# A change to a kernel

A Trainium2 kernel in raw Bass. Each change is traced through the code before it is run; then its result is given, and at the end why.

## The inputs

From the reference program:

~~~python
D_MODEL = 1024
BATCH = 1
SEQ = 256
DEPTH = 2
CTX_LEN = 256
GRID_W = 64
N_BRANCH = 4
BRANCH_W = D_MODEL // 2
RET_HEADS = 4
RET_DH = BRANCH_W // RET_HEADS
RET_CHUNK = 128
SC_KERNEL = 3
CF_KERNEL = 31
ATT_HEADS = 8
ATT_KV_HEADS = 2
ATT_DH = BRANCH_W // ATT_HEADS
ATT_KV_W = ATT_KV_HEADS * ATT_DH
ATT_BLOCK = 128
WINDOW = 128
ROPE_BASE = 10000.0
ROPE_AXIS_FREQS = ATT_DH // 4
EPS = 1e-6
NEG_INF = -1e30
IN_NAMES = ('ret_q', 'ret_k', 'ret_v', 'ret_z',
            'sc_b', 'sc_c', 'sc_x', 'sc_z',
            'cf_glu', 'cf_z',
            'att_q', 'att_k', 'att_v', 'att_z',
            'merge_gates')
IN_SIZES = (BRANCH_W, BRANCH_W, BRANCH_W, BRANCH_W,
            BRANCH_W, BRANCH_W, BRANCH_W, BRANCH_W,
            2 * BRANCH_W, BRANCH_W,
            BRANCH_W, ATT_KV_W, ATT_KV_W, BRANCH_W,
            N_BRANCH * D_MODEL)
IN_TOTAL = sum(IN_SIZES)
N_MIXERS = 2
N_A = (DEPTH + 1) // 2
N_B = DEPTH // 2
D_RNN = D_MODEL
RG_BLOCKS = 4
def setup_inputs(seed=0):
    out = dict(first_inputs(seed))
    for name, value in second_inputs(seed + 1).items():
        if name != "x":
            out[name + "_2"] = value
    return out
def setup_inputs(seed=0):
    import zlib
    import numpy as np
    out = dict(_drawn_inputs(seed))
    spreads = {}
    factors = {'cf_conv_b': 6.894,
     'cf_ln_b': 8.0,
     'att_sink': 8.0,
     'ffn_conv_b_2': 7.082,
     'rg_conv_b_2': 4.303,
     'rg_ba_2': 48.635,
     'rg_bx_2': 22.341,
     'gla_b_alpha_2': 8.0}
    for name, (base, spread) in spreads.items():
        noise = np.random.default_rng([zlib.crc32(name.encode()), seed]).standard_normal(out[name].shape)
        drawn = base * np.exp(spread * noise) if base else spread * noise
        out[name] = jnp.asarray(drawn.astype(out[name].dtype))
    for name, factor in factors.items():
        out[name] = (out[name] * factor).astype(out[name].dtype)
    return out
~~~

## The kernel

This version passes the check below. Parts that the changes do not touch are left out, as marked.

~~~python
from contextlib import ExitStack
import numpy as np
import concourse.bass as bass
from concourse import mybir
F32 = mybir.dt.float32
F32R = mybir.dt.float32r
ACT = mybir.ActivationFunctionType
ALU = mybir.AluOpType
AX_X = mybir.AxisListType.X
P = 128
D = 1024
KT = D // P
S = 256
ST = S // P
BW = 512
BT = BW // P
HEADS = 4
ATT_DH = 64
ATT_SCALE = ATT_DH ** -0.5
K_SCALE = 128 ** -0.5
SC_K, CF_K, FF_K, RG_K = 3, 31, 3, 4
PAD = CF_K // 2
D_FF = 2816
FT = D_FF // P
GLA_H = 4
GLA_DK = 128
# ... lines 27 to 34 stand in the diff
              cf_a=4096, cf_g=4608, cf_z=5120, att_q=5632, att_kv=6144, att_z=6400, gates=6912)
BRANCHES = dict(ret=0, sc=1, cf=2, att=3)
MERGE_ORDER = ("sc", "ret", "att", "cf")
PARAMS = dict(norm_w=2 * 8, gn_w=2 * 4, sc_w=2 * 4 * SC_K, cf_w=2 * 4 * CF_K, cf_b=2 * 4, ln_w=2 * 4, ln_b=2 * 4,
              sink=2 * 8, b_mod=2 * 24, fin_w=8, decay=16, lam=8, c_vec=24,
              ada_b=2 * 48, norm_g=2 * 4 * 8, ff_w=2 * FF_K * 44, ff_b=2 * 44,
              rg_w=RG_K * 8, rg_b=8, rg_ba=8, rg_bx=8, gla_b=4, gla_g=2, gla_z=8 * 16)
TABLES = dict(ident=P, ones=P, turn=P, cos=S, sin=S, ahead=2 * S, behind=2 * S, q_pos=2 * S, k_pos=4,
              band=2 * P, eps=1)
LATE = 8 * P
def offsets(sizes):
    at, out = 0, {}
    for name, n in sizes.items():
        out[name] = (at, n)
        at += n
    return out, at
# ... lines 51 to 55 left out
    def does(self, *names):
        self.n += 1
        for name in names:
            assert name not in self.now, name
            self.now[name] = self.n
        return self.sem, 1
# ... lines 62 to 65 left out
def program(nc, io, counts):
    ctx = ExitStack()
    with ctx:
# ... lines 69 to 93 left out
        h_hi, h_lo = (sbuf(n, KT * 2 * S, F32R)[:].rearrange("p (t s) -> p t s", t=KT) for n in ("h_hi", "h_lo"))
        w_hi, w_lo = ([sbuf(f"{n}{i}", KT * P, F32R)[:].rearrange("p (t n) -> p t n", t=KT) for i in range(PARTS)]
# ... lines 96 to 151 left out
        def rows(at, n):
            c = (4096 if at in ("rg", "post rg", "n3 0") else 14576) + 2 * P * (n % 2)
# ... lines 154 to 162 left out
        gv = carve(13312, ST, D)
# ... lines 164 to 168 left out
        def ff_part(h, n):
            if n >= 2 * KT:
                return (ff_hi if h is h_hi else ff_lo)[:, n - 2 * KT, :]
# ... lines 172 to 198 left out
        stream, w_units, unit_of = [], [], {}
# ... lines 200 to 204 left out
        def split_cols(name, tiles, w, c0, run):
            for j, tile in enumerate(tiles):
                unit_of[tile] = len(w_units)
                w_units.append((len(stream), j, run))
            cols(name, w, c0)
        def section(l, name, i, run):
            tiles = (f"att_k {l}", f"att_v {l}") if name == "att_kv" else [f"{name} {l}.{2 * i + j}" for j in range(2)]
            split_cols(f"w {name} {l}.{i}", tiles, io["w_in"][l], IN_COL[name] + 256 * i, run)
        def split_until(tile):
            i = unit_of[tile]
            u = i
            for v in range(i + 1, min(i + AHEAD + 1, len(w_units))):
# ... lines 217 to 219 left out
        mod_at = {"start": [("mod", 0, i) for i in range(8)],
                  "n1 1": [("ada", 1, i) for i in range(5, 8)],
                  "fin": [("ada", 1, i) for i in range(8, 11)],
                  "n2 0": [("ada", 1, i) for i in range(11, 14)],
                  "rg": [("ada", 1, i) for i in range(14, 19)],
                  "post rg": [("ada", 1, i) for i in range(19, 22)],
                  "n3 0": [("ada", 1, i) for i in range(22, 24)]}
        pairs = KT // 2 * len(MERGE_ORDER)
        mods = [("mod", 0, i) for i in range(8, 12)] + [("mod", 1, i) for i in range(12)]
        adas = [("ada", 0, i) for i in range(24)] + [("ada", 1, i) for i in range(5)]
        merge_mods = [[[]] + [[mods[p], adas[p]] for p in range(pairs - 2)] + [mods[pairs - 2:]],
                      [[]] + [[m] for m in adas[pairs - 2:]]]
        acc_order = [m for layer in merge_mods for pair in layer for m in pair]
        def mod_slabs(at):
            for kind, l, i in mod_at[at]:
                cols(f"w {kind} {l}.{i}", io["w_mod" if kind == "mod" else "ada_w_2"][l], 256 * i)
        mod_slabs("start")
        for l in range(2):
# ... lines 238 to 246 stand in the diff
            for a in ("ret_q", "ret_k", "ret_v", "att_q"):
                for i in range(2):
                    section(l, a, i, run)
            section(l, "att_kv", 0, run)
            for i in range(2):
                section(l, "sc_b", i, run)
                section(l, "sc_z", i, run)
            run = f"merge {l}"
            for a in ("ret_z", "att_z", "cf_z"):
                for i in range(2):
                    section(l, a, i, run)
            for b in MERGE_ORDER:
                for i in range(4):
                    split_cols(f"w gate {l}.{b}.{i}", [f"gate {l}.{b}.{2 * i + j}" for j in range(2)], io["w_in"][l],
                               IN_COL["gates"] + D * BRANCHES[b] + 256 * i, run)
                    split_cols(f"w branch {l}.{b}.{i}", [f"br {l}.{b}.{2 * i + j}" for j in range(2)],
                               io["w_branch"][l, BRANCHES[b]], 256 * i, run)
            for i in range(4):
                split_cols(f"w out {l}.{i}", [f"out {l}.{2 * i + j}" for j in range(2)], io["w_out"][l], 256 * i, run)
        def ffn_slabs(l):
            for i in range(11):
# ... lines 268 to 274 stand in the diff
                for k0 in range(0, FT, 8):
                    n = min(8, FT - k0)
                    for j in range(2):
                        unit_of[f"down {l}.{c}.{k0}.{j}"] = len(w_units)
                        w_units.append((len(stream), j, f"ffn {l}"))
                    stream.append((f"w down {l}.{c}.{k0}", down[:, k0:k0 + n, 256 * c:256 * c + 256], (n, 256)))
        mod_slabs("fin")
        def rg_slab(nm, i):
            split_cols(f"w {nm} {i}", [f"{nm} {2 * i + j}" for j in range(2)], io["rg_w_in_2"][0],
# ... lines 284 to 290 stand in the diff
            stream.append((f"w rg{n}", io[f"rg_w{n}_2"][0].rearrange("g (t p) n -> p (g t) n", p=P), (8, 256)))
        for i in range(1, 4):
            rg_slab("rgg", i)
        mod_slabs("rg")
        for i in range(4):
            split_cols(f"w rgo {i}", [f"y rg.{2 * i + j}" for j in range(2)], io["rg_w_out_2"][0], 256 * i, "rgo")
        mod_slabs("post rg")
        ffn_slabs(0)
        for n, c0, k in (("q", 0, 2), ("k", 512, 2), ("v", 1024, 4), ("r", 2048, 4)):
            for i in range(k):
                split_cols(f"w gla{n} {i}", [f"gla{n} {2 * i + j}" for j in range(2)], io["gla_w_in_2"][0],
                           c0 + 256 * i, "gla")
        for i in range(4):
            split_cols(f"w glao {i}", [f"y gla.{2 * i + j}" for j in range(2)], io["gla_w_out_2"][0], 256 * i, "gla")
        ffn_slabs(1)
        def mod_turns(at, n):
# ... lines 307 to 328 left out
        def _(pe):
# ... lines 330 to 334 left out
            def open_bank(name):
                n = state_["bank"]
                state_["bank"] += 1
                bank_at[name] = n
                if n >= BANKS:
                    pe.wait_ge(*emptied(order[n - BANKS]))
                order.append(name)
                return psum[n % BANKS]
            order = []
            def tile(name, w, c0, rhs, n, free=None):
                out = open_bank(name)
# ... lines 346 to 349 left out
            def unit(name):
                u = unit_of[name]
                pe.wait_ge(*scalar.did(f"hi {u}"))
                pe.wait_ge(*vector.did(f"lo {u}"))
                return w_hi[u % PARTS], w_lo[u % PARTS], f"used unit {u}"
            def part(h, s0):
                return lambda k, n: h[:, k, s0:s0 + n]
            def three_products(out, ws, k, hi, lo, start, stop):
                pe.matmul(out, ws[0][:, k, :], hi, start=start, stop=False)
                pe.matmul(out, ws[0][:, k, :], lo, start=False, stop=False)
                return pe.matmul(out, ws[1][:, k, :], hi, start=False, stop=stop)
            def both_parts(name):
                def ready(k):
                    pe.wait_ge(*scalar.did(f"hi {name}.{k}"))
                    pe.wait_ge(*vector.did(f"lo {name}.{k}"))
                return ready
            def project(name, n, hi=part(h_hi, 0), lo=part(h_lo, 0), ready=None, tiles=KT):
                w = unit(name)
                out = open_bank(name)
                for k in range(tiles):
                    if ready:
# ... lines 371 to 376 stand in the diff
                for t in range(tiles):
                    m = pe.transpose(out[:, P * t:P * t + P], src[:, P * t:P * t + P], ident)
                m.then_inc(*tensor.does("filled turned " + name))
            def mod_contract(m):
                kind, l, i = m
                name = f"{kind} {l}.{i}"
                acc = acc_of(m)
                pe.wait_ge(*vector.did("acc " + name))
                out = open_bank("sum " + name)
                for j in range(2):
                    for c in range(2 if kind == "mod" else 1):
                        o = 2 * j + c if kind == "mod" else j
                        ins = pe.matmul(out[:, o:o + 1], acc[:, 2 * P * c + P * j:2 * P * c + P * j + P], ones[:, 0:1],
                                        start=True, stop=True)
                ins.then_inc(*tensor.does("filled sum " + name))
            def mod_step(at, n):
                todo = mod_at[at]
                name = "%s %d.%d" % todo[n] if n < len(todo) else "end " + at
                w = take("w " + name) if n < len(todo) else None
                out = open_bank("row " + name)
                if w is not None:
                    vecs = csil[:, :, 0:2] if todo[n][0] == "mod" else csil[:, :, 2:3]
# ... lines 399 to 401 left out
                for b in mod_turns(at, n):
                    kind, l, i = todo[b]
# ... lines 404 to 418 left out
            def sum_squares(name, n, tiles):
                out = open_bank(name)
                for k in range(tiles):
                    pe.wait_ge(*scalar.did(f"sq {name}.{k}"))
                    m = pe.matmul(out[:, 0:n], ones_pp, squares(name, k, n), start=k == 0, stop=k == tiles - 1)
                    m.then_inc(*tensor.does(f"summed {name}.{k}", *(["filled " + name] if k == tiles - 1 else [])))
                    yield
            def sum_all(name, n, tiles):
                for _ in sum_squares(name, n, tiles):
                    pass
            def squares(name, k, n):
                return act_t[k % 4][:, 0:n]
            pe.wait_ge(params_landed, 16)
            pe.wait_ge(*scalar.did("csil"))
            for l in range(2):
                nx = 2 * S if l == 0 else S
                groups = (0, 1) if l == 0 else (0,)
                if l == 0:
                    modulations("start", sum_squares("n1 0", 2 * S, KT))
# ... lines 438 to 449 stand in the diff
                    project(f"ret_k {l}.{n}", 2 * S)
                for n in range(BT):
                    project(f"ret_v {l}.{n}", 2 * S)
                    if n:
                        turn_tokens(f"ret_v {l}.{n - 1}", act_t[(n - 1) % 2], 2 * ST)
                for n in range(BT):
                    project(f"att_q {l}.{n}", nx)
                    if n == 0:
                        turn_tokens(f"ret_v {l}.{BT - 1}", act_t[(BT - 1) % 2], 2 * ST)
                project(f"att_k {l}", 2 * S)
                project(f"att_v {l}", 2 * S)
                for i in range(2):
                    for n in ("sc_b", "sc_z"):
                        for j in range(2):
                            project(f"{n} {l}.{2 * i + j}", nx)
                            if (n, i, j) == ("sc_b", 0, 0):
                                turn_tokens(f"att_v {l}", act_t[0], 2 * ST)
                for t in range(ST):
                    out = open_bank(f"kT {l}.{t}")
# ... lines 469 to 472 left out
                for t in range(BT + 1):
                    src = att_q[:, t, 0:S] if t < BT else att_k[:, 0:S]
                    pe.wait_ge(*scalar.did(f"att_q {l}.{t}" if t < BT else f"att_k {l}"))
                    out = open_bank(f"turn {l}.{t}")
# ... lines 477 to 479 left out
                for hd in range(HEADS):
                    out = open_bank(f"state {l}.{hd}")
# ... lines 482 to 488 left out
                def ret_scores(hd, g):
                    name = f"rs {l}.{hd}.{g}"
                    pe.wait_ge(*scalar.did(f"ret_q {l}.{hd}"))
                    out = open_bank(name)
# ... lines 493 to 496 left out
                def ret_out(hd, g):
# ... lines 498 to 500 left out
                    out = open_bank(name)
# ... lines 502 to 517 left out
                def att_scores(i):
                    g, t, q = att[i]
                    keys = 0 if g == 0 else S
                    for s in range(2):
# ... lines 522 to 524 left out
                        out = open_bank(name)
# ... lines 526 to 532 left out
                def att_turn(i):
                    g, t, q = att[i]
                    for s in range(2):
                        name = f"at {l}.{i}.{s}"
                        pe.wait_ge(*vector.did(f"att_p {l}.{i}.{s}"))
                        out = open_bank(name)
# ... lines 539 to 541 left out
                def att_out(i):
                    g, t, q = att[i]
                    name = f"ao {l}.{i}"
                    out = open_bank(name)
# ... lines 546 to 557 left out
                for i in range(len(att) + 2):
                    if i + 1 < len(att):
                        att_scores(i + 1)
                    if gate_of(i):
                        project("%s_z %d.%d" % gate_of(i), nx)
# ... lines 563 to 566 left out
                for hd in range(HEADS):
                    pe.wait_ge(*scalar.did(f"ret_o {l}.{hd}.{groups[-1]}"))
                    name = f"gm {l}.{hd}"
                    out = open_bank(name)
# ... lines 571 to 573 left out
                out = open_bank(name)
# ... lines 575 to 578 left out
                for n in range(2):
                    project(f"cf_z {l}.{n}", nx)
                for hd in range(HEADS):
                    name = f"gv {l}.{hd}"
                    pe.wait_ge(*scalar.did(f"sq {name}"))
                    pe.matmul(open_bank(name)[:, 0:nx], ones_pp, act_t[hd][:, 0:nx], start=True, stop=True)\
                        .then_inc(*tensor.does("filled " + name))
                for n in range(2, BT):
                    project(f"cf_z {l}.{n}", nx)
                sum_all(f"lv {l}", nx, BT)
                for b in MERGE_ORDER:
                    for i in range(4):
                        for m in pair_before(l, b, i):
                            mod_contract(m)
                        for j in range(2):
                            project(f"gate {l}.{b}.{2 * i + j}", nx)
                        for j in range(2):
                            project(f"br {l}.{b}.{2 * i + j}", nx, part(branch_hi, 0), part(branch_lo[b], 0),
                                    None if i or j else both_parts(f"br {l}.{b}"), BT)
                for m in merge_mods[l][-1]:
                    mod_contract(m)
                for n in range(KT):
                    project(f"out {l}.{n}", nx, part(h_hi, out_at(l)), part(h_lo, out_at(l)),
                            None if n else both_parts(f"merged {l}"))
            sum_all("fin", S, KT)
            modulations("fin")
            def ffn(l):
# ... lines 606 to 616 stand in the diff
                    for k0 in range(0, FT, 8):
                        for j in range(2):
                            parts = unit(f"down {l}.{c}.{k0}.{j}")
                            for k in range(k0, min(k0 + 8, FT)):
                                if c == 0 and j == 0:
                                    both_parts(f"ff {l}")(k)
                                m = three_products(outs[j][:, 0:S], parts, k - k0, ff_part(h_hi, k), ff_part(h_lo, k),
                                                   k == 0, k == FT - 1)
                            done = [f"filled y {tag}.{2 * c + j}"] if k == FT - 1 else []
                            m.then_inc(*tensor.does(parts[2], *done))
                    for j in range(2):
                        if c:
                            sum_y(tag, 2 * c - 2 + j)
                for j in range(2):
                    sum_y(tag, KT - 2 + j)
            post_bank = {}
            def sum_y(tag, k):
                if k == 0:
                    post_bank[tag] = open_bank(f"ys {tag}")
                pe.wait_ge(*scalar.did(f"y {tag}.{k}"))
                m = pe.matmul(post_bank[tag][:, 0:S], ones_pp, sq8[:, k, :], start=k == 0, stop=k == KT - 1)
# ... lines 638 to 652 stand in the diff
                slab = "w rga" if nm == "rga" else "w rgx"
                w = take(slab)
                for n in range(KT):
                    gblk, j = n // 2, n % 2
                    out = open_bank(f"{nm} {n}")
                    for i in range(2):
                        pe.wait_ge(*vector.did(f"xc {2 * gblk + i}"))
                        m = pe.matmul(out[:, 0:S], w[:, 2 * gblk + i, P * j:P * j + P], xc[:, 2 * gblk + i, :],
                                      start=i == 0, stop=i == 1)
                    m.then_inc(*tensor.does(f"filled {nm} {n}", *([f"used {slab}"] if n == KT - 1 else [])))
            for n in range(2, KT):
                project(f"rgg {n}", S)
            modulations("rg")
            block_out("rg", both_parts("rg"))
            modulations("post rg")
            ffn(0)
            sum_all("n2 1", S, KT)
            wz, wa = param("gla_z", KT), gla_a
            out = open_bank("gla z")
            for k in range(KT):
                both_parts("n2 1")(k)
                pe.matmul(out[0:16, 0:S], wz[:, k, :], h_hi[:, k, 0:S].bitcast(F32), start=k == 0, stop=False)
                m = pe.matmul(out[0:16, 0:S], wz[:, k, :], h_lo[:, k, 0:S].bitcast(F32), start=False, stop=k == KT - 1)
# ... lines 676 to 678 left out
            for hd in range(GLA_H):
                out = open_bank(f"alpha {hd}")
                pe.matmul(out[:, 0:S], wa[:, P * hd:P * hd + P], zT[0:16, :], start=True, stop=True)\
                    .then_inc(*tensor.does(f"filled alpha {hd}"))
            for nm in ("q", "k"):
                for n in range(GLA_H):
                    project(f"gla{nm} {n}", S)
            for n in range(KT):
                project(f"glav {n}", S)
# ... lines 688 to 690 left out
            for n in range(GLA_H * ST):
                hd, t = n // ST, n % ST
                sl = slice(S * hd + P * t, S * hd + P * t + P)
                for half in range(2):
# ... lines 695 to 698 left out
                    out = open_bank(name)
# ... lines 700 to 707 left out
                if t == 1:
                    out = open_bank(f"cross {hd}")
                    pe.matmul(out[:, 0:P], lv[:, 7, S * hd:S * hd + P], lv[:, 7, S * hd + P:S * hd + S],
                              start=True, stop=True).then_inc(*tensor.does(f"filled cross {hd}"))
                if n % 2 == 0:
                    project(f"glar {n // 2}", S)
            def head_squares(hd):
                out = open_bank(f"gs {hd}")
# ... lines 716 to 720 left out
            for hd in range(GLA_H):
# ... lines 722 to 724 left out
                for e in range(2):
                    name = f"go {2 * hd + e}"
                    out = open_bank(name)
# ... lines 728 to 734 left out
            for n in range(KT // 2, KT):
                project(f"glar {n}", S)
            block_out("gla", both_parts("gla"))
# ... lines 738 to 773 left out
        def _(act):
            def evacuate(name, dst, func=ACT.Copy, also=(), last=True, **kw):
                act.wait_ge(*tensor.did("filled " + name))
                names = list(also) + ([f"emptied {name}"] if last else [])
                src = bank(name)[0:dst.shape[0], 0:int(np.prod(dst.shape[1:]))]
                if len(dst.shape) == 3:
                    src = src.rearrange("p (a b) -> p a b", a=dst.shape[1])
                return nc.scalar.activation(dst, src, func, **kw)\
                    .then_inc(*scalar.does(*names))
            fed = dict(n=0)
            def split_to(last):
                while fed["n"] <= last:
                    u = fed["n"]
                    n, half, _ = w_units[u]
                    act.wait_ge(*landed(n))
                    if u >= PARTS:
                        act.wait_ge(*tensor.did(f"used unit {u - PARTS}"))
                    src = slot_of(n)[:, :, P * half:P * half + P]
                    nc.scalar.activation(w_hi[u % PARTS][:, 0:src.shape[1], :], src, ACT.Copy)\
# ... lines 793 to 799 stand in the diff
            def square_all(name, n, tiles, src, ready=None, also=None):
                for k in range(tiles):
                    if ready:
                        act.wait_ge(*ready(k))
                    if k >= 4:
                        act.wait_ge(*tensor.did(f"summed {name}.{k - 4}"))
                    nc.scalar.activation(act_t[k % 4][:, 0:n], src(k), ACT.Square)\
                        .then_inc(*scalar.does(f"sq {name}.{k}"))
                    if also:
                        also(k)
            warmed = dict(n=0)
            def warm_sqrt(name):
                i = warmed["n"]
                nc.scalar.activation(warm[:, i:i + 1], eps, ACT.Sqrt).then_inc(*scalar.does(f"warm {name}"))
                warmed["n"] += 1
            def deviation(name, n, count):
                evacuate(name, stat[:, 0:n], ACT.Sqrt, [f"dev {name}"], scale=1.0 / count, bias=eps)
            def mod_row(at, n):
                todo = mod_at[at]
                name = "row %s %d.%d" % todo[n] if n < len(todo) else f"row end {at}"
                turned = mod_turns(at, n)
                if n < len(todo):
                    evacuate(name, rows(at, n)[0:2 if todo[n][0] == "mod" else 1, :], also=[name], last=not turned)
                else:
                    act.wait_ge(*tensor.did("filled " + name))
                for b in turned:
                    kind, l, i = todo[b]
# ... lines 827 to 834 left out
                if turned:
                    a.then_inc(*scalar.does("emptied " + name, *["col %s %d.%d" % todo[b] for b in turned]))
# ... lines 837 to 853 left out
            def modulated(name, groups, shift, at=None):
                more = len(mod_at[at]) + 1 if at else 0
                for k in range(KT):
# ... lines 857 to 859 left out
                    for g in groups:
                        a = nc.scalar.activation(h_hi[:, k, S * g:S * g + S], dve_t[k % 4][:, S * g:S * g + S],
                                                 ACT.Identity, bias=shift(k, g))
                    a.then_inc(*scalar.does(f"hi {name}.{k}"))
# ... lines 864 to 871 left out
            for l in range(2):
                nx = 2 * S if l == 0 else S
                groups = (0, 1) if l == 0 else (0,)
                if l == 0:
# ... lines 876 to 879 left out
                    square_all("n1 0", 2 * S, KT, lambda k: xT[:, k, :], None,
                               lambda k: mod_row("start", 4) if k == 3 else None)
                    deviation("n1 0", 2 * S, D)
                    for n in range(5, len(mod_at["start"]) + 1):
                        if n == len(mod_at["start"]):
                            first_units("sc_c 0.0")
                        mod_row("start", n)
                else:
                    first_units("sc_c 1.0")
                    square_all("n1 1", 2 * S, KT, lambda k: xT[:, k, :], lambda k: vector.did(f"x out 0.{k}"))
                    deviation("n1 1", 2 * S, D)
                modulated(f"n1 {l}", (0, 1), lambda k, g: mod1[l][:, k, g:g + 1], "n1 1" if l else None)
# ... lines 892 to 894 left out
                for n in range(BT):
                    split_to(split_until(f"sc_c {l}.{n}"))
                    if n >= 2:
                        act.wait_ge(*vector.did(f"cx {l}.{n - 2}"))
                    evacuate(f"sc_c {l}.{n}", act_t[n % 2][:, 0:nx], also=[f"sc_c {l}.{n}"])
                for n in range(BT):
                    split_to(split_until(f"cf_g {l}.{n}"))
                    if n >= 2:
                        act.wait_ge(*vector.did(f"u {l}.{n - 2}"))
                    evacuate(f"cf_g {l}.{n}", act_t[2 + n % 2][:, 0:nx], ACT.Sigmoid, [f"cf_g {l}.{n}"])
# ... lines 905 to 921 left out
                split_to(split_until(f"sc_b {l}.0"))
                evacuate(f"turned att_v {l}", att_v, also=[f"att_v {l}"])
                for n in range(BT):
                    split_to(split_until(f"sc_z {l}.{n}"))
# ... lines 926 to 984 left out
                def high_parts(b):
                    for t in range(BT):
                        act.wait_ge(*vector.did(f"branch {l}.{b}.{t}"))
                        nc.scalar.activation(branch_hi[:, t, 0:nx], branch[b][:, t, 0:nx], ACT.Copy)\
                            .then_inc(*scalar.does(f"hi br {l}.{b}.{t}"))
                high_parts(MERGE_ORDER[0])
                split_to(split_until(f"att_z {l}.{BT - 1}"))
# ... lines 992 to 1017 left out
                for b in MERGE_ORDER:
# ... lines 1019 to 1021 left out
                    for n in range(KT):
# ... lines 1023 to 1025 left out
                        split_to(split_until(f"gate {l}.{b}.{n}"))
# ... lines 1027 to 1030 left out
                        if n % 2:
                            split_to(split_until(f"br {l}.{b}.{n}"))
# ... lines 1033 to 1035 left out
                for k in range(KT):
                    act.wait_ge(*vector.did(f"merged {l}.{MERGE_ORDER[-1]}.{k}"))
                    nc.scalar.activation(h_hi[:, k, out_at(l):out_at(l) + nx], merged[:, k, 0:nx], ACT.Copy)\
                        .then_inc(*scalar.does(f"hi merged {l}.{k}"))
                for n in range(KT):
                    split_to(split_until(f"out {l}.{n}"))
            warm_sqrt("fin")
            square_all("fin", S, KT, lambda k: xT[:, k, 0:S], lambda k: vector.did(f"x out 1.{k}"))
            deviation("fin", S, D)
            mod_rows("fin")
            def pre_norm(name, ready, l, q, first, at=None):
                first_units(first)
                if name in ("n2 1", "n3 0", "n3 1"):
                    warm_sqrt(name)
                square_all(name, S, KT, lambda k: xT[:, k, 0:S], ready)
                deviation(name, S, D)
# ... lines 1052 to 1058 left out
            def block_out(tag, src, ready):
                first_units(f"y {tag}.0")
                for n in range(KT):
                    act.wait_ge(*vector.did(f"{ready} {n}"))
                    nc.scalar.activation(h_hi[:, n, S:2 * S], src[:, n, :], ACT.Copy).then_inc(*scalar.does(f"hi {tag}.{n}"))
                warm_sqrt(tag)
                for n in range(KT):
                    split_to(split_until(f"y {tag}.{n}"))
                    store_y(tag, n)
                deviation(f"ys {tag}", S, D)
            def ffn(l, ready):
                pre_norm(f"n3 {l}", ready, l, 2, f"ffg {l}.0", None if l else "n3 0")
                fw, fb = param("ff_w", 2, FF_K), param("ff_b", 2)
                m = 0
                for i in range(11):
                    for nm in ("ffg", "ffv"):
                        for j in range(2):
                            n = 2 * i + j
                            c = n + (FT if nm == "ffv" else 0)
                            name = f"{nm} {l}.{n}"
                            split_to(split_until(name))
# ... lines 1080 to 1084 left out
                    for j in range(2):
                        n = 2 * i + j
                        act.wait_ge(*vector.did(f"conv ffg {l}.{n}"))
# ... lines 1088 to 1095 left out
                act.wait_ge(*tensor.did(f"filled ffv {l}.{FT - 1}"))
                for n in range(KT, FT):
                    ff_high(l, n)
                for c in range(4):
                    for k0 in range(0, FT, 8):
                        split_to(unit_of[f"down {l}.{c}.{k0}.1"])
                    if c < 3:
                        split_to(unit_of[f"down {l}.{c + 1}.0.1"])
                    for j in range(2):
                        store_y(f"ffn {l}", 2 * c + j)
                deviation(f"ys ffn {l}", S, D)
            def ff_high(l, n):
                act.wait_ge(*vector.did(f"ff_act {l}.{n}"))
                nc.scalar.activation(ff_part(h_hi, n), ff_act[:, n, :], ACT.Copy).then_inc(*scalar.does(f"hi ff {l}.{n}"))
            pre_norm("n2 0", lambda k: vector.did(f"x fin.{k}"), 0, 0, "rgx 0", "n2 0")
            for n in range(KT):
                projected(f"rgx {n}", xb_pad[:, n, RG_K - 1:], also=[f"xb {n}"])
# ... lines 1113 to 1120 left out
            for n in range(KT):
# ... lines 1122 to 1124 left out
                if n % 2 == 0:
                    split_to(unit_of["rgg 4"] + n // 2)
# ... lines 1127 to 1131 left out
            mod_rows("rg")
            block_out("rg", xc, "rg_y")
            mod_rows("post rg")
            ffn(0, lambda k: vector.did(f"x rg.{k}"))
            pre_norm("n2 1", lambda k: vector.did(f"x ffn 0.{k}"), 1, 0, "glaq 0")
            split_to(split_until("glaq 0"))
# ... lines 1138 to 1161 left out
            evacuate(f"turned glav {KT - 1}", gv[:, :, D - P:D], also=[f"gv {KT - 1}"])
# ... lines 1163 to 1183 left out
        def _(dve):
# ... lines 1185 to 1197 left out
            def normed(name, groups, gain, shift):
                for k in range(KT + 2):
                    if k < KT:
                        if k >= 4:
                            after(f"lo {name}.{k - 4}")
# ... lines 1203 to 1207 left out
                    if k >= 2:
                        i = k - 2
                        dve.wait_ge(*scalar.did(f"hi {name}.{i}"))
                        after(f"normed {name}.{i}")
                        for g in groups:
                            sl = slice(S * g, S * g + S)
                            ins = nc.vector.scalar_tensor_tensor(h_lo[:, i, sl], dve_t[i % 4][:, sl], shift(i, g),
                                                                 h_hi[:, i, sl].bitcast(F32), ALU.add, ALU.subtract)
                            step(ins, *([f"lo {name}.{i}"] if g == groups[-1] else []))
# ... lines 1217 to 1221 left out
            def split_to(last):
                while fed["n"] <= last:
                    u = fed["n"]
                    n, half, _ = w_units[u]
                    dve.wait_ge(*scalar.did(f"hi {u}"))
                    if u >= PARTS:
                        dve.wait_ge(*tensor.did(f"used unit {u - PARTS}"))
                    src = slot_of(n)[:, :, P * half:P * half + P]
                    nk = src.shape[1]
                    step(nc.vector.tensor_tensor(w_lo[u % PARTS][:, 0:nk, :], src,
                                                 w_hi[u % PARTS][:, 0:nk, :].bitcast(F32), ALU.subtract),
                         f"lo {u}", *(["used " + stream[n][0]] if half else []))
                    fed["n"] += 1
            def low_part(name, dst, src, hi):
                dve.wait_ge(*scalar.did("hi " + name))
                step(nc.vector.tensor_tensor(dst, src, hi.bitcast(F32), ALU.subtract), "lo " + name)
# ... lines 1238 to 1244 stand in the diff
            dve.wait_ge(tables_landed, 16)
            at = PARAM_AT["decay"][0]
            both = params[:, at:at + 24]
            dve.wait_ge(*scalar.did("lp exp"))
            step(nc.vector.tensor_scalar(lp[0], lp[1], 2.0, None, ALU.add), "lp0")
            after("lp0")
            step(nc.vector.reciprocal(lp[2], lp[0]), "lp1")
            after("lp1")
            step(nc.vector.tensor_tensor(lp[1], lp[1], lp[2], ALU.mult), "lp2")
            after("lp2")
            step(nc.vector.tensor_tensor(lp[2], lp[1], lp[1], ALU.mult), "lp3")
            after("lp3")
            step(nc.vector.tensor_scalar(lp[3], lp[2], 1.0 / 15, 1.0 / 13, ALU.mult, ALU.add), "lp4")
            for i, d in enumerate((11, 9, 7, 5, 3, 1)):
                after(f"lp{4 + 2 * i}")
                step(nc.vector.tensor_tensor(lp[3], lp[3], lp[2], ALU.mult), f"lp{5 + 2 * i}")
# ... lines 1261 to 1279 left out
            def mod_accumulate(m):
# ... lines 1281 to 1287 left out
                todo = [(k, c, c) for k in range(KT) for c in range(2)] if kind == "mod" else \
                    [(k, k % 2, 2) for k in range(KT)]
                before = {}
                for k, c, v in todo:
                    dst, src, scale = acc[:, 2 * P * c:2 * P * c + 2 * P], w[:, k, :], csil[:, k, v:v + 1]
                    done = [f"acc {name}.{k}.{c}"]
                    if (k, c, v) == todo[-1]:
# ... lines 1295 to 1320 left out
            for l in range(2):
# ... lines 1322 to 1325 left out
                if l:
                    first_units(f"sc_c {l}.0")
                inverse(f"n1 {l}", 2 * S)
                if l == 0:
                    first_units(f"sc_c {l}.0")
# ... lines 1331 to 1334 left out
                normed(f"n1 {l}", (0, 1), lambda k, g: gain1[l][:, k, g:g + 1], lambda k, g: mod1[l][:, k, g:g + 1])
# ... lines 1336 to 1338 left out
                for n in range(BT):
                    split_for(f"sc_x {l}.{n}")
                    dve.wait_ge(*scalar.did(f"sc_c {l}.{n}"))
                    name = f"sc_x {l}.{n}"
# ... lines 1343 to 1361 left out
                for n in range(BT):
                    split_for(f"cf_a {l}.{n}")
                    dve.wait_ge(*scalar.did(f"cf_g {l}.{n}"))
                    name = f"cf_a {l}.{n}"
# ... lines 1366 to 1371 left out
                for k in range(CF_K):
                    for n in range(BT):
                        if (BT * k + n) % 6 == 5:
                            split_to(min(fed["n"], unit_of[f"sc_z {l}.0"]))
# ... lines 1376 to 1584 left out
                for k in range(KT):
                    low_part(f"merged {l}.{k}", h_lo[:, k, out_at(l):out_at(l) + nx], merged[:, k, 0:nx],
                             h_hi[:, k, out_at(l):out_at(l) + nx])
# ... lines 1588 to 1611 left out
            def block_parts(tag, src, l):
                first_units(f"y {tag}.0")
                for n in range(KT):
                    low_part(f"{tag}.{n}", h_lo[:, n, S:2 * S], src[:, n, :], h_hi[:, n, S:2 * S])
                split_to(unit_of[f"y {tag}.{KT - 1}"])
                post(tag, l, 1)
            def ffn(l):
                first_units(f"ffg {l}.0")
                normed2(f"n3 {l}", l, 2)
# ... lines 1621 to 1623 left out
                for i in range(11):
                    for nm in ("ffg", "ffv"):
                        for j in range(2):
                            n = 2 * i + j
                            c = n + (FT if nm == "ffv" else 0)
                            name = f"{nm} {l}.{n}"
# ... lines 1630 to 1632 left out
                            dst = dve_t[n % 4][:, 0:S] if nm == "ffg" else dve_t[n % 4][:, S:2 * S]
# ... lines 1634 to 1636 left out
                            if n >= 4 and nm == "ffv":
# ... lines 1638 to 1643 left out
                    for j in range(2):
                        n = 2 * i + j
                        dve.wait_ge(*scalar.did(f"gelu {l}.{n}"))
                        after(f"conv ffv {l}.{n}")
                        step(nc.vector.tensor_tensor(ff_act[:, n, :], act_t[n % 4][:, S:2 * S], dve_t[n % 4][:, S:2 * S],
                                                     ALU.mult), f"ff_act {l}.{n}")
                    for n in (2 * i - 2, 2 * i - 1):
                        if 0 <= n < KT:
                            low_part(f"ff {l}.{n}", ff_part(h_lo, n), ff_act[:, n, :], ff_part(h_hi, n))
                split_to(unit_of[f"down {l}.0.0.1"])
                for n in range(KT, FT):
                    low_part(f"ff {l}.{n}", ff_part(h_lo, n), ff_act[:, n, :], ff_part(h_hi, n))
                split_to(unit_of[f"down {l}.3.{FT // 8 * 8}.1"])
                post(f"ffn {l}", l, 3)
            settled()
            first_units("rgx 0")
            modulation2(0)
            settled()
            normed2("n2 0", 0, 0)
# ... lines 1663 to 1665 left out
            for n in range(KT):
                split_for(f"rgx {n}")
# ... lines 1668 to 1682 left out
            for n in range(KT):
                dve.wait_ge(*scalar.did(f"a {n}"))
                step(nc.vector.tensor_tensor(a2[:, n, :], rr[:, n, :], rr[:, n, :], ALU.mult), f"a2 {n}")
                if n % 2:
                    split_to(unit_of["rgg 4"] + n // 2)
# ... lines 1688 to 1703 left out
            block_parts("rg", xc, 0)
# ... lines 1705 to 1710 left out
            normed2("n2 1", 1, 0)
# ... lines 1712 to 1730 left out
            for n, i in enumerate(level_order):
                split_to(unit_of["glaq 0"] + 3 + n)
# ... lines 1733 to 1740 left out
            for n, i in enumerate(level_order):
                split_to(min(unit_of["glaq 0"] + 11 + n, unit_of["glar 1"]))
# ... lines 1743 to 1827 left out
    parts = dict(norm_w=cols(a["norm_w"]), gn_w=cols(a["ret_gn_w"]), sc_w=cols(a["sc_conv_w"]), cf_w=cols(a["cf_conv_w"]),
                 cf_b=cols(a["cf_conv_b"]), ln_w=cols(a["cf_ln_w"]), ln_b=cols(a["cf_ln_b"]), sink=rows(a["att_sink"]),
                 b_mod=cols(a["b_mod"]), fin_w=cols(a["final_norm_w"]), decay=rows(a["ret_decay"]),
                 lam=cols(a["rg_lambda_2"]), c_vec=c_vec, ada_b=cols(a["ada_b_2"]), norm_g=cols(a["norm_g_2"]),
                 ff_w=cols(a["ffn_conv_w_2"]), ff_b=cols(a["ffn_conv_b_2"]), rg_w=cols(a["rg_conv_w_2"]),
                 rg_b=cols(a["rg_conv_b_2"]), rg_ba=cols(a["rg_ba_2"]), rg_bx=cols(a["rg_bx_2"]),
                 gla_b=cols(a["gla_b_alpha_2"]), gla_g=cols(a["gla_norm_g_2"]), gla_z=wz)
    for n, v in parts.items():
        assert v.shape == (P, PARAMS[n]), (n, v.shape)
    return np.ascontiguousarray(np.concatenate([parts[n] for n in PARAMS], 1))
def kernel(**inputs):
    import concourse.bacc as _bacc
    from concourse.bass_utils import run_bass_kernel_spmd as _run
    arrays = {n: np.ascontiguousarray(np.asarray(inputs[n])) for n in WEIGHTS}
    arrays["x"] = np.ascontiguousarray(np.asarray(inputs["x"])[0].T)
    arrays["ctx"] = np.ascontiguousarray(np.asarray(inputs["ctx"])[0].T)
# ... lines 1844 to 1850 stand in the diff
    _, counts = build(None)
    nc, again = build(counts)
    assert again == counts
    r = _run(nc, [{f"in_{n}": a for n, a in arrays.items()}], core_ids=[0])
    return np.ascontiguousarray(np.asarray(r.results[0]["out"]).T)[None]
~~~

## The check

Each version is built for the chip and then run in the instruction-level simulator with its race detector on. The run must end, and the outputs must be finite and agree with the reference within bounds. A version can fail by a data race, a semaphore race, a deadlock, NaN or inf, wrong values, a read of memory that it has not written, or a refusal by the build. The simulator fills memory that was never written with NaN and refuses most reads of bytes that still belong to an earlier tile.

## Change 1, to the kernel above

~~~diff
--- before.py
+++ after.py
@@ -27,8 +27,9 @@
 EPS = 1e-6
 LEVELS = (1, 2, 4, 8, 16, 32, 64)
 RING = 3
-PARTS = 3
-AHEAD = 2
+PARTS = 4
+AHEAD = 3
+GROUP = 3
 SLAB = 2048
 BANKS = 8
 IN_COL = dict(ret_q=0, ret_k=512, ret_v=1024, ret_z=1536, sc_b=2048, sc_c=2560, sc_x=3072, sc_z=3584,
@@ -238,9 +239,9 @@
             run = f"in {l}"
             for i in range(2):
                 section(l, "sc_c", i, run)
+                section(l, "sc_x", i, run)
                 if l and i == 0:
                     mod_slabs("n1 1")
-                section(l, "sc_x", i, run)
             for i in range(2):
                 section(l, "cf_g", i, run)
                 section(l, "cf_a", i, run)
@@ -268,7 +269,7 @@
                 for nm, c0 in (("ffg", 0), ("ffv", D_FF)):
                     split_cols(f"w {nm} {l}.{i}", [f"{nm} {l}.{2 * i + j}" for j in range(2)], io["ffn_w_up_2"][l],
                                c0 + 256 * i, f"ffn {l}")
-                    if l == 0 and i == 0 and nm == "ffg":
+                    if l == 0 and i == 0 and nm == "ffv":
                         mod_slabs("n3 0")
             down = by_rows(io["ffn_w_down_2"][l])
             for c in range(4):
@@ -284,7 +285,7 @@
                        256 * i + (D if nm == "rgx" else 0), "rg")
         for i in range(4):
             rg_slab("rgx", i)
-            if i == 0:
+            if i == 1:
                 mod_slabs("n2 0")
         rg_slab("rgg", 0)
         for n in ("a", "x"):
@@ -371,6 +372,15 @@
                         ready(k)
                     m = three_products(out[:, 0:n], w, k, hi(k, n), lo(k, n), k == 0, k == tiles - 1)
                 m.then_inc(*tensor.does("filled " + name, w[2]))
+            def project_group(names, n, ready, hi=part(h_hi, 0), lo=part(h_lo, 0)):
+                ws = [unit(name) for name in names]
+                outs = [open_bank(name) for name in names]
+                for k in range(KT):
+                    ready(k)
+                    for name, w, out in zip(names, ws, outs):
+                        m = three_products(out[:, 0:n], w, k, hi(k, n), lo(k, n), k == 0, k == KT - 1)
+                        if k == KT - 1:
+                            m.then_inc(*tensor.does("filled " + name, w[2]))
             def turn_tokens(name, src, tiles):
                 pe.wait_ge(*scalar.did("rows " + name))
                 out = open_bank("turned " + name)
@@ -438,12 +448,11 @@
                 else:
                     sum_all("n1 1", 2 * S, KT)
                     modulations("n1 1")
-                for a, b in (("sc_c", "sc_x"), ("cf_g", "cf_a")):
-                    for i in range(2):
-                        for n in (a, b):
-                            for j in range(2):
-                                first = (n, i, j) == ("sc_c", 0, 0)
-                                project(f"{n} {l}.{2 * i + j}", nx, ready=both_parts(f"n1 {l}") if first else None)
+                todo = [f"{n} {l}.{2 * i + j}" for a, b in (("sc_c", "sc_x"), ("cf_g", "cf_a")) for i in range(2)
+                        for n in (a, b) for j in range(2)]
+                project_group(todo[:GROUP], nx, both_parts(f"n1 {l}"))
+                for name in todo[GROUP:]:
+                    project(name, nx)
                 for n in range(BT):
                     project(f"ret_q {l}.{n}", nx)
                 for n in range(BT):
@@ -606,11 +615,10 @@
                 sum_all(f"n3 {l}", S, KT)
                 if l == 0:
                     modulations("n3 0")
-                for i in range(11):
-                    for nm in ("ffg", "ffv"):
-                        for j in range(2):
-                            first = (nm, i, j) == ("ffg", 0, 0)
-                            project(f"{nm} {l}.{2 * i + j}", S, ready=both_parts(f"n3 {l}") if first else None)
+                todo = [f"{nm} {l}.{2 * i + j}" for i in range(11) for nm in ("ffg", "ffv") for j in range(2)]
+                project_group(todo[:GROUP], S, both_parts(f"n3 {l}"))
+                for name in todo[GROUP:]:
+                    project(name, S)
                 tag = f"ffn {l}"
                 for c in range(4):
                     outs = [open_bank(f"y {tag}.{2 * c + j}") for j in range(2)]
@@ -638,15 +646,17 @@
                 if k == KT - 1:
                     m.then_inc(*tensor.does(f"filled ys {tag}"))
             def block_out(tag, ready):
-                for n in range(KT):
-                    project(f"y {tag}.{n}", S, part(h_hi, S), part(h_lo, S), ready if n == 0 else None)
-                    if n:
-                        sum_y(tag, n - 1)
+                project_group([f"y {tag}.{n}" for n in range(GROUP)], S, ready, part(h_hi, S), part(h_lo, S))
+                for n in range(GROUP, KT):
+                    project(f"y {tag}.{n}", S, part(h_hi, S), part(h_lo, S))
+                    for m in range(GROUP) if n == GROUP else (n - 1,):
+                        sum_y(tag, m)
                 sum_y(tag, KT - 1)
             sum_all("n2 0", S, KT)
             modulations("n2 0")
-            for n in range(KT):
-                project(f"rgx {n}", S, ready=None if n else both_parts("n2 0"))
+            project_group([f"rgx {n}" for n in range(GROUP)], S, both_parts("n2 0"))
+            for n in range(GROUP, KT):
+                project(f"rgx {n}", S)
             for n in range(2):
                 project(f"rgg {n}", S)
             for nm in ("rga", "rgx2"):
@@ -793,7 +803,7 @@
                         .then_inc(*scalar.does(f"hi {u}"))
                     fed["n"] += 1
             def first_units(tile):
-                split_to(unit_of[tile] + 1)
+                split_to(unit_of[tile] + PARTS - 1)
             def projected(name, dst, func=ACT.Copy, also=(), **kw):
                 split_to(split_until(name))
                 return evacuate(name, dst, func, also, **kw)
@@ -1238,7 +1248,7 @@
             def split_for(tile):
                 split_to(split_until(tile))
             def first_units(tile):
-                split_to(unit_of[tile] + 1)
+                split_to(unit_of[tile] + PARTS - 1)
             def bcast(ap, n):
                 return ap.unsqueeze(2).broadcast_to([ap.shape[0], ap.shape[1], n])
             dve.wait_ge(params_landed, 16)
@@ -1844,7 +1854,7 @@
     arrays["params"] = pack_params(inputs)
     arrays["tables"], arrays["level"] = shape_tables()
     def build(counts):
-        nc = _bacc.Bacc("TRN2", target_bir_lowering=False, num_devices=1)
+        nc = _bacc.Bacc("TRN2", target_bir_lowering=False, num_devices=1, dynamic_dma_scratch_size=4096)
         io = {n: nc.dram_tensor(f"in_{n}", a.shape, F32, kind="ExternalInput").ap() for n, a in arrays.items()}
         io["out"] = nc.dram_tensor("out", (D, S), F32, kind="ExternalOutput").ap()
         return nc, program(nc, io, counts)
~~~

### Trace

1. The diff by hunk.
- `PARTS` goes 3→4, `AHEAD` 2→3, and `GROUP = 3` is new: more `w_hi`/`w_lo` tiles, deeper look-ahead.
- `sc_x` section moves before `mod_slabs("n1 1")`.
- `mod_slabs("n3 0")` moves behind the first `ffv` slab.
- `mod_slabs("n2 0")` moves behind the second `rgx` slab.
- `project_group` is new: three units, three PSUM banks, k outermost.
- The first projections of the input section, the ffn, `block_out` and `rgx` use it; `sum_y` is rescheduled.
- `first_units` on both engines reaches `PARTS - 1` units on.
- The builder gets `dynamic_dma_scratch_size=4096`.

2. Space. Each weight tile is `KT * P` fp32 per partition, 8·128·4 = 4096 B. One more in each list costs 8192 B. The Trainium skill's SBUF page gives a 16 KiB DMA-descriptor scratch; asking for 4096 B returns 12288 B. The net is 4096 B freed, so space closes if the builder honours the argument.

3. Does `project_group` mix accumulations? `outs = [open_bank(name) for name in names]` gives three different banks, and each gets `start` only at its own k = 0 first product and `stop` at its k = 7 third product. The PSUM page states that a starting matmul clears bits only in its own bank, so the interleave leaves the other two sums alone. "filled" and "used unit" are attached to the last matmul of each name. TensorE matmuls complete in program order, so earlier k are covered.

4. Are three units ready for a group? `split_to(unit_of[tile] + PARTS - 1)` makes units 0..3 before the norm, on both engines. `unit` waits for hi and lo of each. Unit u waits for `used unit {u - PARTS}`, which are units of the previous run, already consumed by PE. This closes for sc_c, ffg, rgx, y.

5. Do four first units need a slab behind unread mod slabs? Units 0..3 occupy two slabs.
- Layer 1: sc_c, sc_x, then ada 5–7. Both weight slabs land without touching the ada slabs, and their DVE low parts free the ring for ada 6 and 7.
- rgx 0, rgx 1, then ada 11–13: the same.
- ffg, ffv, then ada 22–23: the same.
- At start, sc_x is stream slab 9 and needs slab 6 released, which PE step 6 does without the end row.

The three moves match the wider `first_units`.

6. `block_out`, trips n = 3..7. At n = 3 sums 0, 1, 2 follow the projection of y 3; n = 4 gives sum 3; n = 7 gives sum 6; sum 7 is last. All eight occur once and in order. Scalar can do `store_y` 0..2 once the group fills. Its request at y 1 is unit 4, needing unit 0 used, which follows the group. All hi parts precede that on Scalar, and the lo parts precede the later splits on Vector. No cycle.

7. Steady look-ahead. At projection i, Scalar now asks for units up to i+3, needing `used unit i-1`. Formerly i+2 with three tiles needed the same i-1. So weight-tile reuse is unchanged. Slab reuse is a separate matter: unit slabs need slab n-3 released, and non-unit slabs in the stream push that onto other consumers.

8. The ffn tail. `ffv 21` now reaches down 0.0.0, 0.0.1 and 0.8.0. The slab of down 0.8 needs the ring slot of ffg slab 10, released by its low parts. Tile reuse needs ffv 20 used. Closed.

9. The rg run. Count units from rgx 0: rgx 0–7 are 0..7, rgg 0–1 are 8, 9 in slab s. The stream then holds `w rga` (s+1) and `w rgx` (s+2), which are not units. After them come rgg 2–3 (units 10, 11, slab s+3), rgg 4–5 (12, 13, slab s+4). All are run "rg".
- Old: rgg 1 is unit 9, look-ahead 11, slab s+3, which needs only slab s released by low parts 8 and 9.
- New: look-ahead 12, slab s+4, which with `RING = 3` needs the slot of s+1, that is `used w rga`.

10. Who gives `used w rga`? PE, at `n == KT - 1` of the rga loop. Its banks: rgx 0..7, rgg 0, rgg 1, rga 0..7 are opened consecutively. rga 7 is eight places after rgg 1, so `pe.wait_ge(*emptied(order[n - BANKS]))` waits for rgg 1 emptied. `projected` on Scalar runs `split_to(split_until(name))` before `evacuate`. If rgg 1 goes through it, Scalar waits at unit 12 for slab s+4, the slab waits for the end of rga, and rga 7 waits for rgg 1 to be emptied by Scalar. That is a closed cycle.

11. Does anything break it? The body of `split_until` after its `for` line and Scalar's rgg lines are left out. The printed loops show the old limit: Scalar and Vector resume at `unit_of["rgg 4"] + n // 2`, unit 12, one unit per two trips. That pacing presumes units up to 11 were already made, as a look-ahead of 2 from rgg 1 with only a run test would leave. A guard that keeps the slab distance under `RING` would have stopped at 9. The explicit resume point also places rgg 4 after the rga work, and the change moves it before.

12. Remaining places. glaq explicit splits on Vector (`+ 3 + n`) wait for hi parts that Scalar now makes no later than before. The glar to glao crossing has no foreign slab between units. `first_units("y rg.0")` needs slabs rgo 0 and 1, whose slots are held by ada 16 and 17, already taken by PE's "rg" modulations. All close.

13. Weighing. Grouping, banks, sums and space hold. The surviving fault is the look-ahead across `w rga` and `w rgx`: unit 12 requested at rgg 1 forms a cycle of Scalar, slab DMA and PE, on every schedule if the left-out test is by run alone. The forecast is a deadlock, with doubt only over those unprinted lines.

Verdict before the run: it deadlocks (chance of passing: 36 in 100).

### Result

The version deadlocked.

~~~text
DeadlockException: Deadlock detected!
simulate(): machine quiescent with 5 timeline(s) still parked — deadlock:
  Core 0: ACT waits for SP, SP waits for PE, PE waits for ACT.
  Core 0: ACT is stuck at I-16248 (EventSemaphore, just before kernel.py:802): slab_landed1 (Sem104) is 800 and must be >= 816. SP I-13884 (DMACopy, kernel.py:765) would add 16, but SP is stuck at it; 33 more instructions would add to it.
  Core 0: SP is stuck at I-13884 (DMACopy, kernel.py:765): tensor_done (Sem100) is 569 and must be >= 570. PE I-8028 (Matmult, kernel.py:670) would add 1, but comes 2 instructions after I-8025, where PE is stuck; 276 more instructions would add to it.
  Core 0: PE is stuck at I-8025 (EventSemaphore, just before kernel.py:670): scalar_done (Sem102) is 825 and must be >= 827. ACT I-16249 (Activation, kernel.py:802) would add 1, but comes 1 instruction after I-16248, where ACT is stuck; 591 more instructions would add to it.
  Core 0: PL is stuck at I-23800 (EventSemaphore): barrier_Pool_Activation_PE_DVE_SP_gather (Sem96) is 0 and must be >= 4. ACT I-23791 (Drain, just after kernel.py:791) would add 1, but comes 980 instructions after I-16248, where ACT is stuck; 3 more instructions would add to it.
  Core 0: DVE is stuck at I-21983 (EventSemaphore, just before kernel.py:1241): scalar_done (Sem102) is 825 and must be >= 826. ACT I-16249 (Activation, kernel.py:802) would add 1, but comes 1 instruction after I-16248, where ACT is stuck; 591 more instructions would add to it.
~~~

## Trying a fix

Steps 9 and 10 found it. ACT parks on `slab_landed1` 816 for unit 12; SP needs `tensor_done` 570, `used w rga`; PE's rga 7 needs `scalar_done` 827, ACT's second increment ahead. A repair must stop rgg 1's look-ahead at unit 11.

~~~diff
--- before.py
+++ after.py
@@ -283,5 +283,5 @@
         def rg_slab(nm, i):
             split_cols(f"w {nm} {i}", [f"{nm} {2 * i + j}" for j in range(2)], io["rg_w_in_2"][0],
-                       256 * i + (D if nm == "rgx" else 0), "rg")
+                       256 * i + (D if nm == "rgx" else 0), "rgg" if nm == "rgg" and i > 1 else "rg")
         for i in range(4):
             rg_slab("rgx", i)
~~~

With rgg 4 to 7 in a run of their own, rgg 1 likely asks no further than unit 11, so Scalar empties its bank, rga 7 proceeds and its slab is released. The explicit splits from `rgg 4` then make units 12 to 15, with tile waits one unit easier than before. The run test in `split_until` is left out, and ffn and gla have not run yet with four tiles; their printed orders close, so passing is more likely. Chance of passing: 80 in 100.

The patched version passed the check.

The pass confirms that unit 12 no longer has to come before rgg 1's bank is emptied, and bears out the try's guess that the left-out tail of `split_until` tests the run. The patch cures the cycle and gives up only the look-ahead from rgg 1, 2 and 3 into rgg 4 to 6, whose units the explicit splits make anyway. The try's "must" is too strong: a stream order in which unit 12's slab takes a slot that low parts free would also break the cycle (not run). The hunks were not tested singly, and the patched version was not run on a chip.

## Why change 1 failed

The rule comes from the kernel's own waits: a slab may be asked for ahead of an evacuation only if its ring slot is freed without that evacuation. `AHEAD = 2` kept to this in the passing kernel, because unit 11's slab takes a slot that low parts free. A chip would hang too: the Trainium skill's page on debugging hangs names unsatisfiable semaphore waits as a cause (not run).

The trace in hindsight. The trace's forecast was right. Steps 9 and 10 decided it, and recounted they hold.

Step 11 rested on the left-out tail of `split_until` and inferred a test by run alone; the patched version, which changes only the run name of rgg 4 to 7, is consistent with that. Step 10's "If rgg 1 goes through it" is supported by the message's counts. The start case of step 5 also leans on unprinted mod lines; the run got past it. No second fault showed.

To carry over. When a look-ahead over split units grows, count the slabs it crosses, including slabs that are not units, and check that the ring slot it needs is freed without the bank whose evacuation comes after the request.
